# A change to a kernel

A Trainium2 kernel in raw Bass. Each change is traced through the code before it is run; then its result is given, and at the end why.

## The inputs

From the reference program:

~~~python
D_MODEL = 1024
BATCH = 1
SEQ = 256
DEPTH = 1
GRID_W = 64
CTX_LEN = 256
ATT_HEADS = 16
ATT_KV_HEADS = 4
ATT_HEAD_DIM = 64
ATT_GROUP = ATT_HEADS // ATT_KV_HEADS
WINDOW = 128
ATT_BLOCK = 128
ROPE_BASE = 10000.0
ATT_SCALE = ATT_HEAD_DIM ** -0.5
ML_HEADS = 4
ML_QK_DIM = 128
ML_V_DIM = 256
ML_CHUNK = 128
D_FF = 2816
CONV_W = 3
EPS = 1e-6
NEG_INF = -1e30
ATT_Q_W = ATT_HEADS * ATT_HEAD_DIM
ATT_KV_W = ATT_KV_HEADS * ATT_HEAD_DIM
ML_QK_W = ML_HEADS * ML_QK_DIM
ML_V_W = ML_HEADS * ML_V_DIM
ML_GATE_W = 2 * 2 * ML_HEADS
IN_SPLITS = (ATT_Q_W, ATT_KV_W, ATT_KV_W, ML_QK_W, ML_QK_W, ML_V_W, ML_V_W, ML_GATE_W, D_MODEL, D_MODEL)
IN_W = ATT_Q_W + 2 * ATT_KV_W + 2 * ML_QK_W + 2 * ML_V_W + ML_GATE_W + 2 * D_MODEL
DEPTH_2 = 2
HEAD_DIM = 64
H_FOX = 8
H_SB = 8
N_HEADS = H_FOX + H_SB
MIX_WIDTH = N_HEADS * HEAD_DIM
ATTN_IN = 3 * MIX_WIDTH + H_FOX
CONV_WIDTH = D_MODEL
CONV_K = 3
FFN_CONV_K = 3
Q_BLOCK = 128
N_ATTN = (DEPTH_2 + 1) // 2
def setup_inputs(seed=0):
    out = dict(first_inputs(seed))
    for name, value in second_inputs(seed + 1).items():
        if name != "x":
            out[name + "_2"] = value
    return out
def setup_inputs(seed=0):
    import zlib
    import numpy as np
    out = dict(_drawn_inputs(seed))
    spreads = {}
    factors = {'norm1_w': 8.0,
     'q_norm_w': 8.0,
     'k_norm_w': 8.0,
     'attn_sink': 8.0,
     'ml_norm_w': 25.28,
     'norm2_w': 7.335,
     'conv_b': 7.72,
     'attn_norm_2': 2.929,
     'fox_q_gain_2': 23.746,
     'fox_k_gain_2': 8.0,
     'sb_q_gain_2': 39.201,
     'sb_k_gain_2': 35.077,
     'conv_norm_2': 8.0,
     'ffn_norm_2': 8.0}
    for name, (base, spread) in spreads.items():
        noise = np.random.default_rng([zlib.crc32(name.encode()), seed]).standard_normal(out[name].shape)
        drawn = base * np.exp(spread * noise) if base else spread * noise
        out[name] = jnp.asarray(drawn.astype(out[name].dtype))
    for name, factor in factors.items():
        out[name] = (out[name] * factor).astype(out[name].dtype)
    return out
~~~

## The kernel

This version passes the check below. Parts that the changes do not touch are left out, as marked.

~~~python
import concourse.bass as bass
from concourse import mybir
from contextlib import ExitStack
import numpy as np
P = 128
D = 1024
KC = D // P
T = 256
HD = 64
FF = 2816
NF = FF // P
RING = 6
NEG = -1e30
EPS = 1e-6
W_IN_JOBS = (["mk"] * 4 + ["mq"] * 4 + ["mv"] * 4 + ["ak"] * 2 + ["mv"] * 4 + ["av"] * 2 + ["aq"] * 8 + ["mo"] * 8
# ... lines 16 to 19 left out
S_OUT2 = S_ATT2 + 24
S_FFN2 = S_OUT2 + KC
S_CONV = S_FFN2 + 3 * NF
S_FFN3 = S_CONV + 4 * KC
S_END = S_FFN3 + 3 * NF
# ... lines 25 to 32 left out
    for _, _behind, _count in MOD_BATCHES:
        if _behind == _s:
            STREAM += [("mod", _n + _i) for _i in range(_count)]
            _n += _count
STREAM += [("w", s) for s in range(S_BRANCH, S_END)]
# ... lines 38 to 43 stand in the diff
    late = n - held_of(first) + 1
    if i <= late:
        return first + (0 if i == 0 else (ups + 1) * i - 1) + j
    return first + (ups + 1) * late - 1 + ups + ups * (i - late - 1) + j
def down_block(first, ups, n, i):
# ... lines 49 to 60 left out
C_IDENT, C_ONES, C_MASKA, C_SELQ = 0, 128, 256, 384
# ... lines 62 to 67 left out
PC = {}
# ... lines 69 to 75 left out
A_KT, A_QT, A_V, A_AK, A_AV, A_AQ, A_MO, A_WORK = 0, 2048, 3072, 7168, 8192, 9216, 11264, 13312
A_END = A_WORK + 3584
GATE_P = 100
def build(nc, xc_d, ccol_d, params_d, const_d, const1_d, const2_d, wgate_d, wf_d, stream_d, out_d):
# ... lines 80 to 82 left out
    with ctx:
# ... lines 84 to 91 left out
        Hh = sb("Hh", [P, KC, 2 * T], f32r)
        Hl = sb("Hl", [P, KC, 2 * T], f32r)
# ... lines 94 to 99 left out
        MOD = sb("mod", [P, KC, 2, 2])
        MODB = sb("modb", [P, 4 * KC])
        SC = sb("sc", [P, 2 * KC])
        SM = sb("sm", [P, 344])
# ... lines 104 to 106 left out
        PS = ctx.enter_context(nc.psum_tensor("ps", [P, 8, 512], f32))
        ident = K0[:, C_IDENT:C_IDENT + P]
        ones = K0[:, C_ONES:C_ONES + P]
        maskA = K0[:, C_MASKA:C_MASKA + P]
        def pr(name, a=0, b=None, rows=slice(None)):
            lo, hi = PC[name]
# ... lines 113 to 127 left out
        sq = ar(A_V, 4096).rearrange("p (k t) -> p k t", k=KC)
        work = ar(A_WORK, 3584)
        n_v, n_y, n_t, n_r = (work[:, 512 * i:512 * i + 512] for i in range(4))
        h32 = work[:, 2048:3072].rearrange("p (s t) -> p s t", s=4)
        epsc = SM[:, 0:1]
# ... lines 133 to 161 left out
        rest_done = [sem("rest_by_gpsimd"), sem("rest_by_vector")]
        blk_done = sem("blk_done")
# ... lines 164 to 169 left out
        S = {n: sem(n) for n in (
# ... lines 171 to 179 left out
            "sect_t", "mod_t", "mod_copy", "ss_ready", "gates_ps", "u_t", "st_done", "bc_done", "qk_done", "pv_done", "rot_done", "rstd_bc", "sc_done",
# ... lines 181 to 185 left out
        def _(sp):
            def load(r, m=None):
                if r >= RING:
# ... lines 189 to 191 left out
                    elif m is None:
# ... lines 193 to 195 left out
                src = stream_d[r] if m is None else stream_d[bass.ds(r + RING * m, 1)].rearrange("a p n -> p (a n)")
# ... lines 197 to 219 left out
        def _(pool):
# ... lines 221 to 226 left out
            def rest(s, m=None):
                pool.wait_ge(hi_done, s + 1 if m is None else s + 1 + RING * m)
# ... lines 229 to 236 left out
            while s < S_END:
# ... lines 238 to 243 left out
                    s += RING * LOOPS[starts[0]]
                else:
                    if s == S_ATT2:
                        pool.wait_ge(S["att_out"], 8)
# ... lines 248 to 253 stand in the diff
        gp_bank, gp_after, gp_before = [], [], []
        _own, _n = [], {"a": 0, "v": 0}
        for q, kind in enumerate(W_IN_JOBS):
            if kind in ("mv", "av"):
# ... lines 258 to 292 left out
        def held_pair(first, n, i):
            if first == S_BRANCH or i < n - 2:
                return dh[:, i % 2, :], dl[:, i % 2, :]
            return Hh[:, KC - n + i, T:2 * T], Hl[:, KC - n + i, T:2 * T]
        DOWN = {S_BRANCH: 0, S_FFN1: KC, S_FFN2: KC + NF, S_CONV: KC + 2 * NF, S_FFN3: 2 * KC + 2 * NF}
# ... lines 298 to 326 left out
        f_P = [work[:, 384 * i:384 * i + 384] for i in range(3)]
        f_PT = [work[:, 1152:1536]] + [ar(6912 + 384 * i, 384) for i in range(3)]
        cfk, cfq, selr = Hh[:, 1, T:2 * T], Hh[:, 2, T:2 * T], Hh[:, 3, T:T + 8]
        identr, maskr = Hh[:, 0, T:T + P], Hh[:, 0, T + P:2 * T]
# ... lines 331 to 336 stand in the diff
        spread2 = KX[:, C2_N:2 * C2_N]
        def fin_out(i):
            return PS[:, 4 + i % 2, T:2 * T] if i < 8 else PS[:, 0 if i < 12 else i % 2, 0:T]
# ... lines 340 to 347 stand in the diff
            def mm3(out, lh, ll, rh, rl, start, stop):
                pe.matmul(out, lh, rh, start=start, stop=False, skip_group_check=True)
                pe.matmul(out, lh, rl, start=False, stop=False, skip_group_check=True)
                return pe.matmul(out, ll, rh, start=False, stop=stop, skip_group_check=True)
            def w(s, k):
                return whi[:, s % RING, k * P:(k + 1) * P], wlo[:, s % RING, k * P:(k + 1) * P]
            def product_t(s, out, c0, n, norm=None, att=False):
                for k in range(KC):
                    if att:
                        pe.wait_ge(S["t_lo"], KC + k + 1)
# ... lines 358 to 364 stand in the diff
                    if norm is not None:
                        pe.wait_ge(S["hl_done"], HU[norm] + k + 1)
                    wide = min(width, 512)
                    for half in range(width // wide):
                        cols = slice(width * c + wide * half, width * c + wide * half + wide)
                        wh_, wl_ = whi[:, s % RING, cols], wlo[:, s % RING, cols]
                        for tt, (out, first) in at(half):
                            tok = slice(tt * P, tt * P + P)
                            pe.matmul(out, Hh[:, k, tok], wh_, start=k == 0 and first, stop=False,
                                      skip_group_check=True)
                            pe.matmul(out, Hl[:, k, tok], wh_, start=False, stop=False, skip_group_check=True)
                            mm = pe.matmul(out, Hh[:, k, tok], wl_, start=False, stop=k == KC - 1,
                                           skip_group_check=True)
                mm.then_inc(blk_done, 1)
            def product_k(s, rh, rl, first, last):
# ... lines 380 to 382 left out
                mm.then_inc(blk_done, 1)
            def product_k_pair(sa, a, sb_, b):
                for n in range(KC):
                    out = PS[:, n // 2, (n % 2) * T:(n % 2) * T + T]
                    mm = mm3(out, *w(sa, n), *a, False, False)
                    if n == KC - 1:
                        mm.then_inc(blk_done, 1)
                    mm = mm3(out, *w(sb_, n), *b, False, True)
# ... lines 391 to 404 stand in the diff
                r = RAW_OF_MOD[n]
                wait_raw(pe, r)
                for half in range(2):
                    j = 2 * s + half
# ... lines 409 to 411 left out
                if n == 8:
                    pe.wait_ge(s_k0, 16)
                    pe.wait_ge(S["sq_sum"], KC - 1)
                    pe.matmul(PS[:, 1, :], ones, sq[:, 0, :], start=True, stop=True).then_inc(S["ss_ready"], 1)
# ... lines 416 to 444 left out
            for k in range(KC):
                pe.wait_ge(S["hl_done"], 2 * k + 2)
                mm = mm3(PS[0:GATE_P, 2, :], wgh[:, k, :], wgl[:, k, :], Hh[:, k, :], Hl[:, k, :],
# ... lines 448 to 450 left out
                for q in range(2):
                    mm = mm3(PS[:, q, :], *w(q, k), Hh[:, k, :], Hl[:, k, :], k == 0, k == KC - 1)
                    if k == KC - 1:
                        mm.then_inc(blk_done, 1)
            def gp_job(q):
                kind, bank = W_IN_JOBS[q], gp_bank[q]
                if gp_before[q] is not None:
# ... lines 458 to 603 left out
            def att_scores(st):
# ... lines 605 to 619 left out
                for half in range(2):
                    pe.matmul(PS[:, banks[half], cols], identm, maskm[qt], start=False, stop=True,
                              skip_group_check=True).then_inc(S["sc_done"], 1)
# ... lines 623 to 631 left out
            def att_values(b):
# ... lines 633 to 635 left out
                for kt in range(4):
                    for half in range(2):
                        kv = 2 * (b // 4) + half
                        mm = pe.matmul(PS[HD * half:HD * half + HD, 6, 0:T], avN[:, kt, HD * kv:HD * kv + HD],
                                       a_PT[b % 2][:, half, kt, :, :].rearrange("p q n -> p (q n)"),
                                       start=kt == 0, stop=kt == 3, skip_group_check=True)
                mm.then_inc(S["av_done"], 1)
            def att_recips(b):
                pe.wait_ge(S["recip"], b + 1)
                for qt in range(2):
                    for half in range(2):
                        u = 4 * b + 2 * qt + half
                        mm = pe.matmul(PS[HD * half:HD * half + HD, 6, T + P * qt:T + P * qt + P],
                                       rinv[:, u:u + 1].broadcast_to((P, HD)), ident, start=True, stop=True,
                                       skip_group_check=True)
# ... lines 651 to 692 left out
            def ffn(f, norm):
                nf = FFN_STARTS.index(f)
                base = DOWN[f]
                def step(i, m=None):
                    def v(n, per):
                        return n if m is None else n + per * m
                    for j in range(2):
                        s = up_block(f, 2, NF, i, j)
                        pe.wait_ge(rest_done[0], v(REST_COUNT[s], 4))
                        if i >= 2 and j == (1 if f == S_FFN1 else 0):
                            pe.wait_ge(S["down_lo"], v(base + i - 1, 2))
# ... lines 704 to 711 stand in the diff
                        s = down_block(f, 2, NF, i - 1)
                        pe.wait_ge(rest_done[1], v(REST_COUNT[s], 2))
                        pe.wait_ge(S["down_lo"], v(base + i, 2))
                        product_k(s, dh[:, (i - 1) % 2, :], dl[:, (i - 1) % 2, :], i == 1, False)
                step(0)
                step(1)
                with pe.Fori(0, LOOPS[f]) as m:
# ... lines 719 to 723 left out
            sumsq(1)
            ffn(S_FFN1, 1)
            sumsq(2)
# ... lines 727 to 743 left out
            for k in range(KC):
                wait_rest(pe, S_ATT2 + k)
                product_n(S_ATT2 + k, D, k, lambda half: [(tt, (PS[:, 2 * tt + half, :], True)) for tt in range(2)],
                          norm=2)
# ... lines 748 to 754 left out
            def forget_gates():
                pe.wait_ge(S["wg_lo"], 2)
                for k in range(KC):
                    mm = mm3(PS[0:8, 7, 0:T], wfh[:, k, :], wfl[:, k, :], Hh[:, k, 0:T], Hl[:, k, 0:T],
# ... lines 759 to 770 left out
            def sb_later(h):
                pe.wait_ge(S["sb_sp"], 2 * h + 2)
                pe.wait_ge(S["sb_spm"], h + 1)
                bank = 2 + h % 2
                pe.matmul(PS[:, bank, 0:T], tri, sbS[h % 2][:, 0:T], start=True, stop=False, skip_group_check=True)
                pe.matmul(PS[:, bank, P:T], ones, sbS[h % 2][:, T:T + P], start=False, stop=True,
                          skip_group_check=True)
                pe.matmul(PS[:, bank, T:T + P], tri, sbS[h % 2][:, T:T + P], start=False, stop=True,
                          skip_group_check=True).then_inc(S["r_done"], 1)
# ... lines 780 to 783 left out
            def sb_values(b):
# ... lines 785 to 787 left out
                bank = out_bank(b)
# ... lines 789 to 797 left out
            def fox_scores(h):
                rows, b = half_of(h)
                bank = 2 + h % 2
# ... lines 801 to 807 left out
                for qt, cols in enumerate(FOX_Q):
                    n = P * (qt + 1)
                    out = PS[:, bank, cols]
                    pe.matmul(out, sel.broadcast_to((P, P)), cfk[:, 0:n], start=True, stop=False,
                              skip_group_check=True)
                    pe.matmul(out, cfq[:, P * qt:P * qt + P], sel.broadcast_to((P, n)), start=False, stop=False,
                              skip_group_check=True)
                    pe.matmul(PS[:, bank, cols.stop - P:cols.stop], identr, maskr, start=False, stop=False,
                              skip_group_check=True)
                    pe.matmul(out, q2[rows, 8 + 2 * b, P * qt:P * qt + P], q2[rows, 9 + 2 * b, 0:n],
                              start=False, stop=True, skip_group_check=True).then_inc(S["fs_done"], 1)
# ... lines 819 to 828 left out
            def fox_values(b):
                pe.wait_ge(S["fox_pt"], 2 * b + 2)
                bank = out_bank(4 + b)
                for half in range(2):
                    v = slice(HD * (2 * b + half), HD * (2 * b + half) + HD)
                    pe.matmul(PS[HD * half:HD * half + HD, bank, 0:T], v2[:, 0, v], f_PT[(2 * b + half) % 4][:, 0:T],
                              start=True, stop=False, skip_group_check=True)
                for half in range(2):
                    v = slice(HD * (2 * b + half), HD * (2 * b + half) + HD)
                    mm = pe.matmul(PS[HD * half:HD * half + HD, bank, P:T], v2[:, 1, v],
                                   f_PT[(2 * b + half) % 4][:, T:T + P], start=False, stop=True,
                                   skip_group_check=True)
                mm.then_inc(S["fv_done"], 1)
            def out_half(n, half):
                wait_rest(pe, S_OUT2 + n)
# ... lines 844 to 848 left out
                for m in range(4 * half, 4 * half + 4):
                    mm = mm3(PS[:, m // 2, (m % 2) * T:(m % 2) * T + T], *w(S_OUT2 + n, m), *out_rows(n),
                             n == 0 and m % 2 == 0, False)
                if half == 1:
                    mm.then_inc(blk_done, 1)
# ... lines 854 to 893 left out
            for n in (4, 5):
                wait_rest(pe, S_OUT2 + n)
                pe.wait_ge(S["t2_lo"], n + 1)
                product_k(S_OUT2 + n, *out_rows(n), False, False)
            for n in (6, 7):
                wait_rest(pe, S_OUT2 + n)
            pe.wait_ge(S["t2_lo"], 8)
            product_k_pair(S_OUT2 + 6, out_rows(6), S_OUT2 + 7, out_rows(7))
            ffn(S_FFN2, 3)
            for i in range(KC):
                for j in range(3):
                    s, m = up_block(S_CONV, 3, KC, i, j), 3 * i + j
                    wait_rest(pe, s)
                    if m >= 4:
                        pi, pj = divmod(m - 4, 3)
# ... lines 909 to 916 stand in the diff
                    down(S_CONV, 3, KC, i - 1)
            last_downs(S_CONV, 3, KC)
            ffn(S_FFN3, 5)
        @block.scalar
        def _(act):
            nxt = [0]
            def split_hi(s, m=None):
                r = RAW_OF_W[s]
                if m is None:
                    wait_raw(act, r)
                    if s >= RING:
                        act.wait_ge(blk_done, s - RING + 1)
                else:
                    act.wait_ge(raw_in[r % RING], 16 * (r // RING + 1) + 16 * m)
                    act.wait_ge(blk_done, s - RING + 1 + RING * m)
                act.activation(whi[:, s % RING, :], raw[:, r % RING, :], ACT.Copy).then_inc(hi_done, 1)
            def splits_upto(s):
                while nxt[0] < min(s + 1, S_END):
                    split_hi(nxt[0])
                    nxt[0] += 1
            act.preload_act_table_set("silu_and_others")
# ... lines 938 to 942 left out
            def squares(n):
                width = 2 * T if n == 0 else T
                for k in range(KC):
                    if n == 0:
                        if k % 4 == 0:
                            act.wait_ge(s_x[k // 4], 16)
                    else:
# ... lines 950 to 958 stand in the diff
            def norm_hi(n, u, shift=None):
                act.wait_ge(S["h32_done"], HU[n] + u + 1)
                k, v = divmod(u, 2) if n == 0 else (u, 0)
                out = Hh[:, k, v * T:v * T + T]
                if shift is None:
                    act.activation(out, h32[:, u % 4, :], ACT.Copy).then_inc(S["hh_done"], 1)
                else:
                    act.activation(out, h32[:, u % 4, :], ACT.Identity, bias=shift).then_inc(S["hh_done"], 1)
            act.preload_act_table_set("natural_log_exp_and_others")
# ... lines 968 to 972 left out
            splits_upto(1)
            act.wait_ge(S["mod_ready"], 1)
            for u in range(2 * KC):
# ... lines 976 to 978 left out
                act.activation(Hh[:, k, v * T:v * T + T], sq[:, k, v * T:v * T + T], ACT.Identity,
                               bias=MOD[:, k, 0, v:v + 1], scale=SC[:, u:u + 1]).then_inc(S["hh_done"], 1)
                if u % 4 == 3 and u < 15:
                    splits_upto(2 + u // 4)
            act.wait_ge(S["gate_add"], 1)
            splits_upto(RING - 1)
            def evac(q):
                kind, bank = W_IN_JOBS[q], gp_bank[q]
                if kind != "mv" or q in (MV_A, MV_B):
                    act.wait_ge(blk_done, q + 1)
                if kind == "mk":
                    if q == 0:
                        act.wait_ge(S["wg_lo"], 1)
                    act.activation(kT[:, q, :], PS[:, bank, :], ACT.Copy, scale=float(P) ** -0.5)\
                       .then_inc(S["evac_a"], 1)
                elif kind == "mq":
                    act.activation(qT[:, q - 4, :], PS[:, bank, 0:T], ACT.Copy).then_inc(S["evac_a"], 1)
# ... lines 996 to 1002 left out
                elif kind in ("mo", "ga", "gm"):
# ... lines 1004 to 1008 left out
                    act.activation(dst, PS[:, bank, 0:T], ACT.Sigmoid if kind == "ga" else ACT.Copy)\
                       .then_inc(S["evac_a"], 1)
                elif kind in ("ak", "aq"):
# ... lines 1012 to 1017 left out
                    act.activation(sqr[i % 2][:, 0:n], PS[:, bank, 0:n], ACT.Square).then_inc(S["qk_sq"], 1)
                splits_upto(splittable(q))
# ... lines 1020 to 1024 left out
            act.activation(gl[fl], gl[fl], ACT.Exp, scale=-1.0).then_inc(S["gate_act"], 1)
            act.wait_ge(S["gate_act"], 2)
            act.activation(gl[fl], gl[fl], ACT.Ln, bias=1.0).then_inc(S["gate_act"], 1)
# ... lines 1028 to 1038 left out
            for i, (rows, bank, n) in enumerate(((4, 7, 2 * T), (16, 6, T))):
# ... lines 1040 to 1044 left out
                act.activation(y, y, ACT.Exp, scale=-0.5).then_inc(S["row_act"], 1)
            for h in range(5):
                if h < 4:
# ... lines 1048 to 1050 left out
                    for d in range(2):
                        for c in range(2):
                            r = 32 * d + h
                            act.activation(p_ctx(h)[:, d, T * c:T * c + T], PS[:, 4, T * d:T * d + T], ACT.Exp,
                                           bias=uT[:, 2 + c, r:r + 1]).then_inc(S["ctx_exp"], 1)
# ... lines 1056 to 1067 left out
            act.activation(ms_y, mss, ACT.Ln, bias=epsc, scale=1.0 / T).then_inc(S["ml_act"], 1)
            act.wait_ge(S["ml_act"], 1)
            act.activation(ms_y, ms_y, ACT.Exp, scale=-0.5).then_inc(S["ml_act"], 1)
            act.preload_act_table_set("sigmoid_and_others")
            act.activation(ar(A_MO, 2048), ar(A_MO, 2048), ACT.Sigmoid).then_inc(S["sig_done"], 1)
            act.wait_ge(S["pv_done"], 4)
            for i in range(KC + 2):
                if i < KC:
                    evac(GA + i)
                if i >= 2:
                    j = i - 2
                    act.wait_ge(S["ml_m32"], j + 1)
                    act.activation(Hh[:, j, T:2 * T], PS[:, 6 + j % 2, 0:T], ACT.Copy).then_inc(S["t_hi"], 1)
            act.preload_act_table_set("natural_log_exp_and_others")
            for st in range(STEPS + 3):
                if st < STEPS:
                    for half in range(2):
# ... lines 1085 to 1088 left out
                        act.activation(a_P[u % 4], PS[:, SCORE_BANKS[st % 2][half], :], ACT.Exp, bias=nmx[:, u:u + 1],
                                       accum_out=rsum[:, u:u + 1]).then_inc(S["att_exp"], 1)
                        act.activation(esk[:, u:u + 1], nmx[:, u:u + 1], ACT.Exp, bias=pr("sink", u, u + 1))\
# ... lines 1092 to 1100 left out
            splits_upto(S_BRANCH + RING - 1)
            for i in range(KC):
                act.wait_ge(S["att_out"], i + 1)
                act.activation(Hh[:, i, 0:T], attT[:, i, :], ACT.Copy).then_inc(S["t_hi"], 1)
            act.preload_act_table_set("sigmoid_and_others")
            act.activation(ar(A_V + 2048, 2048), ar(A_V + 2048, 2048), ACT.Sigmoid).then_inc(S["sig_done"], 1)
            for i in range(KC):
                act.wait_ge(S["mix_y"], 3 * i + 3)
                if i >= 2:
                    act.wait_ge(blk_done, down_block(S_BRANCH, 2, KC, i - 2) + 1)
                act.activation(dh[:, i % 2, :], PS[:, 4 + 2 * (i % 2), 0:T], ACT.Copy).then_inc(S["down_hi"], 1)
# ... lines 1112 to 1122 stand in the diff
                squares(n)
                rsqrt_start(n)
                for u in range(KC):
                    norm_hi(n, u, None if shift is None else shift(u))
            def ffn(f):
                nf, base = FFN_STARTS.index(f), DOWN[f]
                act.preload_act_table_set("silu_and_others")
                splits_upto(f + 5)
                def step(i, m=None):
                    def v(n, per):
                        return n if m is None else n + per * m
                    def splits(s):
                        if m is None:
                            splits_upto(s + RING)
# ... lines 1137 to 1139 left out
                    for j in range(2):
                        tc = TC[slot][j]
                        if f == S_FFN1:
                            act.wait_ge(blk_done, v(up_block(f, 2, NF, i, j) + 1, RING))
# ... lines 1144 to 1148 left out
                        bias = cwb[:, slot, 6 + j:7 + j] if f == S_FFN1 else 0.0
                        act.activation(tc, PS[:, 4 + 2 * slot + j, 0:T], ACT.Identity, bias=bias,
                                       scale=cwb[:, slot, 3 * j:3 * j + 1]).then_inc(S["centre"], 1)
# ... lines 1152 to 1157 left out
                    if 2 <= i < NF - 2:
                        act.wait_ge(blk_done, v(down_block(f, 2, NF, i - 2) + 1, RING))
# ... lines 1160 to 1170 left out
                splits_upto(f + 3 * NF + 3)
            norm(1, lambda u: MODB[:, 8 + u:9 + u])
# ... lines 1173 to 1175 left out
            norm(2)
            def row_rsqrt(g):
                act.wait_ge(S["st_done"], 10 + 4 * g + 4)
                act.activation(rr2[0][0:8, :], PS[0:8, g % 2, 0:T], ACT.Ln, bias=epsc[0:8], scale=1.0 / HD)\
                   .then_inc(S["row_act"], 1)
                act.wait_ge(S["row_act"], 4 + 2 * g + 1)
                act.activation(rr2[0][0:8, :], rr2[0][0:8, :], ACT.Exp, scale=-0.5).then_inc(S["row_act"], 1)
            for k in range(KC):
                splits_upto(S_ATT2 + k + RING)
            def sb_logs(h):
# ... lines 1186 to 1191 left out
                act.activation(L, L, ACT.Exp, scale=-1.0).then_inc(S["sb_l"], 1)
                act.wait_ge(S["sb_l"], 3 * h + 2)
                act.activation(L, L, ACT.Ln, bias=1.0).then_inc(S["sb_l"], 1)
# ... lines 1195 to 1200 left out
            def fox_exps(h):
# ... lines 1202 to 1204 left out
                for qt, cols in enumerate(FOX_Q):
                    u = 2 * h + qt
                    act.activation(f_P[h % 3][:, cols], PS[:, 2 + h % 2, cols], ACT.Exp, bias=foxnm[:, u:u + 1],
                                   accum_out=foxsum[:, u:u + 1]).then_inc(S["fox_exp"], 1)
            for j in range(18):
# ... lines 1210 to 1223 left out
                if j < 16:
                    act.wait_ge(blk_done, S_ATT2 + KC + j + 1)
# ... lines 1226 to 1230 left out
                    if j == 4:
# ... lines 1232 to 1234 left out
                        act.activation(fr[1][0:8, :], fr[1][0:8, :], ACT.Exp, scale=-1.0).then_inc(S["f_act"], 1)
                        act.wait_ge(S["f_act"], 2)
                        act.activation(fr[1][0:8, :], fr[1][0:8, :], ACT.Ln, bias=1.0).then_inc(S["f_act"], 1)
                    splits_upto(S_ATT2 + KC + j + RING)
            for h in range(1, 12):
                if h < 8:
                    fox_exps(h)
                if h == 3:
# ... lines 1243 to 1250 stand in the diff
            splits_upto(S_CONV + 5)
            for i in range(KC):
                first = up_block(S_CONV, 3, KC, i, 0)
                act.wait_ge(S["mix_cu"], 6 * i + 1)
# ... lines 1255 to 1257 left out
                splits_upto(first + RING)
                act.wait_ge(S["mix_cu"], 6 * i + 2)
                if i >= 2:
                    act.wait_ge(S["down_lo"], DOWN[S_CONV] + i - 1)
                act.activation(mixT[i % 2], PS[:, 4 + (3 * i + 1) % 4, 0:T], ACT.Copy, scale=pr("mixw", 3 * i + 2, 3 * i + 3))\
                   .then_inc(S["mix_t"], 1)
                act.wait_ge(S["mix_cu"], 6 * i + 6)
                if 2 <= i < KC - 2:
                    act.wait_ge(blk_done, down_block(S_CONV, 3, KC, i - 2) + 1)
                splits_upto(first + 1 + RING)
                act.activation(held_pair(S_CONV, KC, i)[0], PS[:, 4 + (3 * i + 2) % 4, 0:T], ACT.Copy).then_inc(S["down_hi"], 1)
                splits_upto(first + (3 if 1 <= i <= KC - held_of(S_CONV) else 2) + RING)
            splits_upto(S_FFN3 + 3)
            norm_late(5, lambda k: pr("fnorm1", k, k + 1))
            ffn(S_FFN3)
        @block.vector
        def _(dve):
# ... lines 1275 to 1280 left out
            dve.memset(epsc, EPS).then_inc(S["small"], 1)
# ... lines 1282 to 1299 left out
            def newton(v, y, t, r, ss, scale, ready, wait_y):
                wait_y(1)
                link(dve.tensor_scalar(v, ss, scale, EPS, ALU.mult, ALU.add))
                wait_y(2)
                link(dve.scalar_tensor_tensor(t, v, -0.5, y, ALU.mult, ALU.mult))
                link(dve.tensor_tensor(t, t, y, ALU.mult))
                dve.scalar_tensor_tensor(r, t, 1.5, y, ALU.add, ALU.mult).then_inc(ready, 1)
            def first_norm():
                for k in range(1, KC):
# ... lines 1309 to 1311 left out
                    dve.tensor_tensor(sq[:, 0, :], sq[:, 0, :], sq[:, k, :], ALU.add).then_inc(S["sq_sum"], 1)
                dve.wait_ge(S["ss_ready"], 1)
                newton(n_v, n_y, n_t, n_r, PS[:, 1, :], 1.0 / D, S["newton"],
                       lambda x: dve.wait_ge(S["y0_done"], x))
                dve.wait_ge(S["newton"], 1)
                for k in range(KC):
                    dve.tensor_tensor(sq[:, k, :], X[:, k, :], n_r, ALU.mult).then_inc(S["x_unit"], 1)
                dve.wait_ge(s_par, 16)
                mod_finish()
                for u in range(2 * KC + 1):
                    if u < 2 * KC:
# ... lines 1323 to 1327 left out
                        dve.tensor_scalar(PS[:, 5, T * (u % 2):T * (u % 2) + T], sq[:, k, v * T:v * T + T],
                                          SC[:, u:u + 1], MOD[:, k, 0, v:v + 1], ALU.mult, ALU.add)\
                           .then_inc(S["h32_done"], 1)
                    if u >= 1:
                        k, v = divmod(u - 1, 2)
                        dve.wait_ge(S["hh_done"], u)
                        dve.wait_ge(S["h32_done"], u)
                        dve.tensor_tensor(Hl[:, k, v * T:v * T + T], PS[:, 5, T * ((u - 1) % 2):T * ((u - 1) % 2) + T],
                                          Hh[:, k, v * T:v * T + T].bitcast(f32), ALU.subtract)\
# ... lines 1337 to 1343 stand in the diff
                    if u < KC:
                        if u >= 4:
                            dve.wait_ge(S["hl_done"], HU[n] + u - 3)
                        dve.scalar_tensor_tensor(h32[:, u % 4, :], X[:, u, 0:T], scale(u), n_r[:, 0:T],
                                                 ALU.mult, ALU.mult).then_inc(S["h32_done"], 1)
                    if u >= 1:
                        w_ = u - 1
                        dve.wait_ge(S["hh_done"], HU[n] + w_ + 1)
                        hi = Hh[:, w_, 0:T].bitcast(f32)
                        if shift is None:
                            dve.tensor_tensor(Hl[:, w_, 0:T], h32[:, w_ % 4, :], hi, ALU.subtract)\
                               .then_inc(S["hl_done"], 1)
                        else:
                            dve.scalar_tensor_tensor(Hl[:, w_, 0:T], h32[:, w_ % 4, :], shift(w_), hi,
# ... lines 1358 to 1392 left out
            def evac(q):
                kind, bank = W_IN_JOBS[q], gp_bank[q]
                if kind == "mv" and q in (MV_A, MV_B):
                    dve.wait_ge(blk_done, q + 1)
# ... lines 1397 to 1399 left out
                elif kind == "av" and q > AV:
                    dve.wait_ge(blk_done, q + 1)
                    dve.tensor_copy(avN[:, 2:4, :].rearrange("p t n -> p (t n)"), PS[:, 3, :])\
                       .then_inc(S["evac_v"], 1)
                elif kind == "ak":
# ... lines 1405 to 1407 left out
                    dve.scalar_tensor_tensor(turned_cos[q - AK], PS[:, bank, 0:T], pr("kn"), cos, ALU.mult, ALU.mult)
                    dve.tensor_scalar(akT[:, q - AK, :], PS[:, bank, :], pr("kn"), None, ALU.mult)\
# ... lines 1410 to 1507 left out
            def ml_norms():
                dve.wait_ge(S["ml_sq"], 8)
                newton(ms_v, ms_y, ms_t, ms_r, mss, 1.0 / T, S["ml_norm"], lambda x: dve.wait_ge(S["ml_act"], x))
# ... lines 1511 to 1572 left out
            for i in range(KC):
                dve.wait_ge(S["t_hi"], KC + i + 1)
                dve.wait_ge(S["att_out"], i + 1)
                dve.tensor_tensor(Hl[:, i, 0:T], attT[:, i, :], Hh[:, i, 0:T].bitcast(f32), ALU.subtract)\
                   .then_inc(S["t_lo"], 1)
            dve.wait_ge(S["sig_done"], 2)
            for i in range(KC):
                pm, pa = (PS[:, 4 + 2 * (i % 2) + j, 0:T] for j in range(2))
                y = work[:, 1536 + 256 * (i % 2):1792 + 256 * (i % 2)]
                dve.wait_ge(blk_done, up_block(S_BRANCH, 2, KC, i, 1) + 1)
# ... lines 1583 to 1591 left out
            def wait_sums(n, last, k):
                if k < KC - 2:
                    dve.wait_ge(S["sums_out"], 3 * (n - 1) + k // 2 + 1)
                else:
                    dve.wait_ge(blk_done, last + 1)
            def add_to_x(n, last, gate=None):
                for k in range(KC):
                    wait_sums(n, last, k)
                    acc = PS[:, k // 2, (k % 2) * T:(k % 2) * T + T]
                    done = S["fin"] if n == 6 else S["x_ready"]
                    if gate is None:
# ... lines 1603 to 1606 left out
            def add_and_norm_late(n, last, scale):
                for k in range(KC + 1):
                    if k < KC:
                        wait_sums(n, last, k)
                        acc = PS[:, k // 2, (k % 2) * T:(k % 2) * T + T]
                        dve.tensor_tensor(X[:, k, 0:T], acc, X[:, k, 0:T], ALU.add).then_inc(S["x_ready"], 1)
                    if k >= 1:
                        w_ = k - 1
                        dve.wait_ge(S["x_ready"], 8 * (n - 1) + w_ + 1)
                        dve.wait_ge(S["hh_done"], HU[n] + w_ + 1)
                        dve.scalar_tensor_tensor(Hl[:, w_, 0:T], X[:, w_, 0:T], scale(w_),
# ... lines 1618 to 1624 stand in the diff
                nf = FFN_STARTS.index(f)
                base = DOWN[f]
                cw = FFP[f][0]
                gate = 1 if f == S_FFN1 else 0
                copies = NF * nf
                def copy_taps(i, m=None):
                    lo = PC[cw][0] + 8 * i
                    src = PR[:, lo:lo + 8] if m is None else PR[:, bass.ds(lo + 16 * m, 8)]
                    dve.tensor_copy(cwb[:, i % 2, :], src).then_inc(S["cw_copy"], 1)
                def rest(s, m=None):
                    dve.wait_ge(hi_done, s + 1 if m is None else s + 1 + RING * m)
                    dve.tensor_tensor(wlo[:, s % RING, :], raw[:, RAW_OF_W[s] % RING, :],
                                      whi[:, s % RING, :].bitcast(f32), ALU.subtract).then_inc(rest_done[1], 1)
                def step(i, m=None):
                    def v(n, per):
                        return n if m is None else n + per * m
# ... lines 1641 to 1643 left out
                    for j in range(2):
                        u, tc = PS[:, 4 + 2 * slot + j, :], TC[slot][j]
                        if f != S_FFN1:
                            dve.wait_ge(blk_done, v(up_block(f, 2, NF, i, j) + 1, RING))
                            dve.tensor_tensor(u[:, 0:T], u[:, 0:T], n_r[:, 0:T], ALU.mult).then_inc(S["scaled"], 1)
# ... lines 1649 to 1653 left out
                        for n, (lo, hi, src) in enumerate(parts):
# ... lines 1655 to 1657 left out
                            dve.scalar_tensor_tensor(tc[:, lo:hi], u[:, src:src + hi - lo],
                                                     cwb[:, slot, 3 * j + 1 + n:3 * j + 2 + n], tc[:, lo:hi],
                                                     ALU.mult, ALU.add).then_inc(S["conv"], 1)
                    dve.wait_ge(S["conv"], v(4 * NF * nf + 4 * i + 4, 8))
                    if m is not None or i + 2 < NF:
# ... lines 1663 to 1667 left out
                    hi, lo = held_pair(f, NF, i)
                    dve.tensor_tensor(lo, h, hi.bitcast(f32), ALU.subtract).then_inc(S["down_lo"], 1)
# ... lines 1670 to 1680 left out
            norm(1, lambda u: sc2[:, u:u + 1], lambda u: MODB[:, 8 + u:9 + u])
# ... lines 1682 to 1687 left out
            norm(2, lambda u: pr("anorm", u, u + 1))
            def row_rstd(g):
                dve.wait_ge(S["st_done"], 10 + 4 * g + 4)
                newton(rr2[1][0:8, :], rr2[0][0:8, :], fr[2][0:8, :], rr2[2 + g][0:8, :], PS[0:8, g % 2, 0:T],
# ... lines 1692 to 1743 left out
            def out_lo(n):
                dve.wait_ge(S["t2_hi"], n + 1)
                hi, lo = out_rows(n)
                dve.tensor_tensor(lo, PS[:, 6 + n % 2, 0:T], hi.bitcast(f32), ALU.subtract).then_inc(S["t2_lo"], 1)
# ... lines 1748 to 1765 left out
            dve.wait_ge(blk_done, S_ATT2 + KC)
# ... lines 1767 to 1813 left out
            for i in range(KC):
# ... lines 1815 to 1817 left out
                dve.wait_ge(blk_done, first + 1)
                dve.tensor_tensor(c_, c_, n_r[:, T:2 * T], ALU.mult).then_inc(S["mix_cu"], 1)
                dve.wait_ge(blk_done, first + 2)
# ... lines 1821 to 1828 left out
                dve.wait_ge(blk_done, first + 3)
                dve.tensor_tensor(b_, b_, n_r[:, 0:T], ALU.mult).then_inc(S["mix_cu"], 1)
                dve.wait_ge(S["mix_cu"], 6 * i + 5)
                dve.tensor_tensor(b_, b_, t, ALU.mult).then_inc(S["mix_cu"], 1)
                dve.wait_ge(S["down_hi"], DOWN[S_CONV] + i + 1)
                hi, lo = held_pair(S_CONV, KC, i)
                dve.tensor_tensor(lo, b_, hi.bitcast(f32), ALU.subtract).then_inc(S["down_lo"], 1)
# ... lines 1836 to 1855 left out
def layout(inp):
# ... lines 1857 to 1904 left out
    def put(name, a):
        lo, hi = PC[name]
# ... lines 1907 to 1979 left out
~~~

## The check

Each version is built for the chip and then run in the instruction-level simulator with its race detector on. The run must end, and the outputs must be finite and agree with the reference within bounds. A version can fail by a data race, a semaphore race, a deadlock, NaN or inf, wrong values, a read of memory that it has not written, or a refusal by the build. The simulator fills memory that was never written with NaN and refuses most reads of bytes that still belong to an earlier tile.

## Change 1, to the kernel above

~~~diff
--- before.py
+++ after.py
@@ -38,6 +38,7 @@
 RAW_OF_W = {s: r for r, (kind, s) in enumerate(STREAM) if kind == "w"}
 RAW_OF_MOD = {n: r for r, (kind, n) in enumerate(STREAM) if kind == "mod"}
 FFN_STARTS = (S_FFN1, S_FFN2, S_FFN3)
+LATE_STARTS = {S_FFN2 + 2: 3, S_CONV + 2: 4, S_FFN3 + 2: 5}
 def held_of(first):
     return 3 if first == S_BRANCH else 4
 def up_block(first, ups, n, i, j):
@@ -248,6 +249,8 @@
                         pool.wait_ge(S["x_ready"], 8)
                         pool.dma_start(KX[:, 0:C2_N], const2_d).then_inc(s_kx2, 16)
                         pool.dma_start(ar(A_MO, KC * 8), wf_d).then_inc(s_wf, 16)
+                    if s in LATE_STARTS:
+                        pool.wait_ge(S["x_ready"], 8 * LATE_STARTS[s])
                     if not BY_VECTOR[s]:
                         rest(s)
                     s += 1
@@ -331,6 +334,8 @@
         foxnm, foxsum, foxinv = SM[:, 292:308], SM[:, 308:324], SM[:, 324:340]
         FOX_Q = (slice(0, P), slice(P, P + T))
         def out_rows(n):
+            if n >= 6:
+                return [x[:, n - 5, T:2 * T] for x in (Hh, Hl)]
             return [x[:, (n + 4) % KC, T:2 * T] if n < 4 else x[:, n - 4, 0:T] for x in (Hh, Hl)]
         tri = KX[:, C2_TRI:C2_TRI + 128]
         strict = KX[:, C2_MS:C2_MS + 384]
@@ -340,8 +345,10 @@
         def fin_before(i):
             return i - 1 if i < 13 else i - 2
         LATE = 3
-        def ss_bank(n):
-            return 1 if n == 0 else 4 if n < LATE else 3
+        def ss_out(n):
+            if n == 0:
+                return PS[:, 1, :]
+            return PS[:, 4, 0:T] if n < LATE else PS[:, 7, T:2 * T]
         FFP = {S_FFN1: ("cw0", 0), S_FFN2: ("cw1", 1), S_FFN3: ("cw2", 2)}
         @block.tensor
         def _(pe):
@@ -358,7 +365,12 @@
                     if norm is not None:
                         pe.wait_ge(S["hl_done"], HU[norm] + (2 * k + 2 if norm == 0 else k + 1))
                     mm = mm3(out, *w(s, k), Hh[:, k, c0:c0 + n], Hl[:, k, c0:c0 + n], k == 0, k == KC - 1)
-                mm.then_inc(blk_done, 1)
+                    if k == KC - 1:
+                        mm.then_inc(blk_done, 1)
+                    if norm is not None and norm >= LATE and k == KC - 3:
+                        sumsq(norm, 0, KC - 2)
+                if norm is not None and norm >= LATE:
+                    sumsq(norm, KC - 2, KC)
             def product_n(s, width, k0, at, norm=None):
                 for c in range(D // width):
                     k = k0 + c
@@ -391,14 +403,13 @@
                     if n % 2 == 1 and n < KC - 1:
                         mm.then_inc(S["sums_out"], 1)
                 mm.then_inc(blk_done, 1)
-            def sumsq(n):
-                width, bank = (2 * T if n == 0 else T), ss_bank(n)
-                if n >= LATE:
-                    pe.wait_ge(S["x_ready"], 8 * n)
-                for k in range(KC):
+            def sumsq(n, lo=0, hi=KC):
+                for k in range(lo, hi):
                     pe.wait_ge(S["sq_ready"], 8 * n + k + 1)
-                    mm = pe.matmul(PS[:, bank, 0:width], ones, sq[:, k, 0:width], start=k == 0, stop=k == KC - 1)
-                mm.then_inc(S["ss_ready"], 1)
+                    mm = pe.matmul(ss_out(n), ones, sq[:, k, 0:T], start=k == 0, stop=k == KC - 1,
+                                   skip_group_check=True)
+                    if k == KC - 1:
+                        mm.then_inc(S["ss_ready"], 1)
             pe.wait_ge(S["silu_c"], 1)
             for n in range(MOD_FIRST):
                 k, s = divmod(n, 2)
@@ -704,8 +715,6 @@
                         elif i >= 2:
                             pe.wait_ge(S["conv"], v(4 * NF * nf + 4 * (i - 2) + 2 * j + 2, 8))
                         product_t(s, PS[:, 4 + 2 * (i % 2) + j, 0:T], 0, T, norm if (i, j) == (0, 0) else None)
-                        if (i, j) == (0, 0) and norm >= LATE:
-                            sumsq(norm)
                     if 1 <= i <= NF - held_of(f):
                         if i == 1 and m is None:
                             pe.wait_ge(S["newton"], norm + 1)
@@ -909,8 +918,6 @@
                         pe.wait_ge(*((S["cu_c"], pi + 1), (S["mix_cu"], 6 * pi + 4),
                                      (S["down_lo"], DOWN[S_CONV] + pi + 1))[pj])
                     product_t(s, PS[:, 4 + m % 4, 0:T], 0, T, 4 if m == 0 else None)
-                    if m == 0:
-                        sumsq(4)
                 if i == 1:
                     pe.wait_ge(S["newton"], 5)
                 if 1 <= i <= KC - held_of(S_CONV):
@@ -950,9 +957,9 @@
                         act.wait_ge(S["x_ready"], 8 * (n - 1) + k + 1)
                     act.activation(sq[:, k, 0:width], X[:, k, 0:width], ACT.Square).then_inc(S["sq_ready"], 1)
             def rsqrt_start(n):
-                width, bank = (2 * T if n == 0 else T), ss_bank(n)
+                width = 2 * T if n == 0 else T
                 act.wait_ge(S["ss_ready"], n + 1)
-                act.activation(n_y[:, 0:width], PS[:, bank, 0:width], ACT.Ln, bias=epsc, scale=1.0 / D)\
+                act.activation(n_y[:, 0:width], ss_out(n), ACT.Ln, bias=epsc, scale=1.0 / D)\
                    .then_inc(S["y0_done"], 1)
                 act.wait_ge(S["y0_done"], 2 * n + 1)
                 act.activation(n_y[:, 0:width], n_y[:, 0:width], ACT.Exp, scale=-0.5).then_inc(S["y0_done"], 1)
@@ -1112,11 +1119,11 @@
                 splits_upto(up_block(S_BRANCH, 2, KC, i, 1) + RING)
             splits_upto(S_FFN1 + 3)
             def norm_late(n, scale):
-                act.preload_act_table_set("natural_log_exp_and_others")
                 for k in range(KC):
                     act.wait_ge(S["x_ready"], 8 * (n - 1) + k + 1)
                     act.activation(Hh[:, k, 0:T], X[:, k, 0:T], ACT.Copy, scale=scale(k)).then_inc(S["hh_done"], 1)
                     act.activation(sq[:, k, 0:T], X[:, k, 0:T], ACT.Square).then_inc(S["sq_ready"], 1)
+                act.preload_act_table_set("natural_log_exp_and_others")
                 rsqrt_start(n)
             def norm(n, shift=None):
                 act.preload_act_table_set("natural_log_exp_and_others")
@@ -1243,8 +1250,7 @@
                     out_hi(3)
                 if h in (5, 7, 9, 11):
                     out_hi(4 + (h - 5) // 2)
-            for i in range(KC):
-                splits_upto(S_OUT2 + i + RING)
+            splits_upto(S_FFN2 + 3)
             norm_late(3, lambda k: pr("fnorm0", k, k + 1))
             ffn(S_FFN2)
             norm_late(4, lambda k: pr("cnorm", k, k + 1))
@@ -1337,7 +1343,7 @@
                            .then_inc(S["hl_done"], 1)
             def norm(n, scale, shift=None):
                 dve.wait_ge(S["ss_ready"], n + 1)
-                newton(n_v[:, 0:T], n_y[:, 0:T], n_t[:, 0:T], n_r[:, 0:T], PS[:, ss_bank(n), 0:T],
+                newton(n_v[:, 0:T], n_y[:, 0:T], n_t[:, 0:T], n_r[:, 0:T], ss_out(n),
                        1.0 / D, S["newton"], lambda x: dve.wait_ge(S["y0_done"], 2 * n + x))
                 dve.wait_ge(S["newton"], n + 1)
                 for u in range(KC + 1):
@@ -1618,7 +1624,7 @@
                                                  Hh[:, w_, 0:T].bitcast(f32), ALU.mult, ALU.subtract)\
                            .then_inc(S["hl_done"], 1)
                 dve.wait_ge(S["ss_ready"], n + 1)
-                newton(n_v[:, 0:T], n_y[:, 0:T], n_t[:, 0:T], n_r[:, 0:T], PS[:, ss_bank(n), 0:T],
+                newton(n_v[:, 0:T], n_y[:, 0:T], n_t[:, 0:T], n_r[:, 0:T], ss_out(n),
                        1.0 / D, S["newton"], lambda x: dve.wait_ge(S["y0_done"], 2 * n + x))
                 dve.wait_ge(S["newton"], n + 1)
             def ffn(f):
~~~

### Trace

1. The hunks, in order.
- New `LATE_STARTS` has keys S_FFN2+2, S_CONV+2 and S_FFN3+2, with values 3, 4 and 5.
- The gpsimd loop gains a wait on `x_ready` (24, 32, 40) at those blocks.
- `out_rows(6)` and `out_rows(7)` move from rows 2, 3 columns 0:T to rows 1, 2 columns T:2T of Hh and Hl.
- `ss_bank` becomes `ss_out`. Late norms move from bank 3 to bank 7, columns T:2T.
- `product_t` calls `sumsq` in two parts for norms 3, 4 and 5.
- `sumsq` takes lo and hi, and loses the wait on `x_ready` 8n.
- The two old `sumsq` calls (ffn, conv) go.
- `rsqrt_start` and the two `newton` calls read `ss_out(n)`.
- `norm_late` preloads its table set after the squares.
- The scalar splits before norm 3 stop at S_FFN2+3. Before, they ran to S_OUT2+13 = S_FFN2+5.

2. Can the new gpsimd wait close a cycle? At S_FFN2+2 it needs `x_ready` 24, the eight adds of `add_and_norm_late(3)`. Those need `sums_out` and `blk_done` from the OUT2 pair, whose weight rests are all earlier blocks on the gpsimd queue. For k ≥ 1 the vector loop also waits `hh_done`, which the scalar engine raises in `norm_late(3)`. The scalar engine first runs `splits_upto(S_FFN2 + 3)`. Its last split needs `blk_done` ≥ S_FFN2+3-6+1 = S_FFN2-2 = S_OUT2+6, reached before the pair. Its raw slot was last held by S_OUT2+5. Nothing there needs the rest of S_FFN2+2. The same count holds for S_CONV+2 (32) and S_FFN3+2 (40), where every block of the previous phase has a lower index.

3. Could a key fall among blocks skipped by `s += RING * LOOPS[...]`? The looped steps begin at i = 2, and `up_block` gives f + 3*2 - 1 = f+5. The keys are f+2, before it. The exact start of the skipped range is in left-out lines, but no printed wait places it at f+2.

4. Does the scalar engine now stop too early for some consumer? After S_FFN2+3 come `norm_late(3)` and then `splits_upto(f + 5)` in `ffn`. `rsqrt_start(3)` needs `ss_ready` 4, which needs only PE block S_FFN2, already split. Blocks f, f+1, f+2 and f+3 feed steps 0 and 1. The first down is f+4, after them. FFN3 already ran with `splits_upto(S_FFN3 + 3)` and the same `ffn`. Whether the vector engine takes the rest of S_FFN2+4 before its adds lies in left-out lines.

5. The removed splits also ordered memory. Their last wait was `blk_done` ≥ S_FFN2, so no `Hh[:, k, 0:T]` write of norm 3 could precede the end of the pair. Now `norm_late(3)` writes row k after `x_ready` 16+k+1, and the add for k < 6 waits `sums_out` 6+k//2+1, raised in the middle of the pair. Old rows 2 and 3 would have been overwritten while later columns n still read them. The new rows 1 and 2 in T:2T are outside every 0:T write. Rows 0 and 1 in 0:T (n = 4, 5) are read by blocks issued before the pair. The Trainium skill's TensorE page states that matmuls complete in program order, so `sums_out` covers those reads. This closes.

6. Are the new places free when `out_hi(6)` and `out_hi(7)` write them? `cfk` is Hh row 1 T:2T and `cfq` is Hh row 2 T:2T, both read by `fox_scores(h)` for h up to 7. The scalar loop calls `out_hi(6)` at h = 9 and `out_hi(7)` at h = 11, after `fox_exps(7)`. That function reads `foxnm` and the bank filled by the h = 7 matmuls, whose final one raises `fs_done`. `cfk` and `cfq` are then dead. For Hl rows 1 and 2 in T:2T no printed reader exists in that phase. `held_pair` uses rows 6 and 7 there, with n = 8 or 22 and i ≥ n-2. `out_rows(0..3)` uses rows 4 to 7. No overlap shows.

7. `norm_late(3)` also writes `sq[:, k, 0:T]` earlier than before. sq starts at arena 3072, and its row 7 covers 6656 to 6912 in 0:T. `f_PT` slots begin at 6912, so they do not meet. The PE passed `t2_lo` 8 before the pair, so all PE attention reads precede `sums_out`, and the scalar writes follow `x_ready` 17.

8. `sumsq` inside block S_FFN2: k = 0..5 of the product run to bank 4. After k == KC-3 = 5 come six ones-matmuls waiting `sq_ready` 25..30, then product k = 6, 7 and `blk_done`, then two matmuls waiting 31 and 32, the second raising `ss_ready` to 4. Squares and hi parts alternate on the scalar engine, and each needs only `x_ready`. No step waits on `ss_ready` before that. `sumsq` is defined after `product_t` but before any call with norm ≥ 3. Norms 1 and 2 still call `sumsq(n)` over 0..8, one increment each. Norm 0 keeps its own matmul into bank 1, and `ss_out(0)` is that full bank.

9. The start flag of k = 0 clears written bits over bank 7 only. The open product group is in bank 4, and for conv m = 0 also bank 4. The next group in bank 7 starts its own `start=True` after the sum's last matmul, so no partial sum is lost. The later clear leaves the data of T:2T in place.

10. Bank 7 before the sum: at n = 3 its last readers are `out_hi(7)` and `out_lo(7)` through `PS[:, 6 + n % 2, 0:T]`, ordered by `t2_lo` 8. At n = 4 the last use is i = 21, slot 1, j = 1. At n = 5 it is m = 23 (4+23%4 = 7). Those values become the held down inputs; the waits inside the final downs are left out, but the downs must have their lo parts. The dropped `x_ready` wait guarded accumulator bank 3, no longer written here. Downs into banks 0 to 3 still come after `newton`.

11. Bank 7 after the sum: who else touches it while it is read? The scalar Ln and the vector `tensor_scalar` of `newton` read T:2T. The PE writes 0:T of bank 7 for i = 1, j = 1 (block f+3), and in conv at m = 3. Before that write only the gpsimd rest count is waited on. `pe.wait_ge(S["newton"], norm + 1)` comes after both j of step 1, and after m = 3..5 in conv. So no semaphore orders the f+3 matmuls after these reads. The bytes differ: columns 256:512 against 0:256. The skill's PSUM page says that different addresses in one bank and quadrant still collide, but only if accessed at the same time.

12. How far apart are they? After `ss_ready` the PE runs f+1 and f+2, 48 matmuls of 256 columns, about 109 ns each at best by the skill's warm gap formula, thus at least about 5 µs. The table load was issued before the `ss_ready` wait. One Ln over 256 columns and one 256-wide vector read follow, each under 1 µs. Even with the whole 2.66 µs table switch after `ss_ready`, both reads end before f+3. The conv case has blocks m = 1, 2 between, the same distance. Byte overlap is absent and simultaneous access is unlikely. A detector that demands a semaphore per bank would object, which the printed lines do not decide.

13. The table move: Copy and Square now run under the previous set. The skill calls copy filler in every set. The build also inserts missing loads. Values do not change.

14. Weighing: the deadlock, overwrite and accumulation suspicions close on printed waits. The riskiest new access is the bank 7 T:2T read against the f+3 product in the same bank. Disjoint columns and two intervening blocks separate them, not a semaphore. The forecast is a pass, with a PSUM bank conflict as the main alternative.

Verdict before the run: it passes the check (chance of passing: 64 in 100).

### Result

The version failed with a data race.

~~~text
PsumBankConflict: PSUM bank conflict (core 0): PE WRITE(ps) and the earlier DVE READ(ps) both use PSUM bank 7, partitions 0-31, and nothing orders them: the earlier instruction is DVE instruction #799 and engine PE is only synchronized with DVE instructions through #798.
Prior Instruction I-11746 : DVE TensorScalarPtr wait:S[y0_done]>=7 out=[dt.float32@arena_set+13312:[[16896, 128], [1, 256]]] in=[dt.float32@ps_set+3840:[[4096, 128], [1, 256]], 0.0009765625, 0.000001] op0=AluOpType.mult reverse0=False op1=AluOpType.add reverse1=False apply_transpose=False is_tensor_scalar_addr=False is_scalar_tensor_tensor=False is_tensor_tensor_scan=False negate_second_output=False  update:S[v_chain]++1
Current Instruction I-6129 :  PE Matmult wait:S[rest_by_gpsimd]>=160 out=[dt.float32@ps_set+3584:[[4096, 128], [1, 256]]] in=[dt.float32r@Hh_set:[[4096, 128], [1, 256]], dt.float32r@whi_set+3072:[[6144, 128], [1, 128]]] start_tensor_calc=True stop_tensor_calc=False tile_size=(128, 128) tile_position=(0, 0) 
  Fi
~~~

## Trying a fix

Step 11 found this: the DVE read, `y0_done>=7` at `ps_set+3840`, is `newton`'s first, on bank 7; the PE write at `ps_set+3584` is block f+3. Bank order is required before it, so the existing `newton` wait belongs there; conv's m = 3 likewise. The message is cut.

~~~diff
--- before.py
+++ after.py
@@ -715,8 +715,8 @@
                         elif i >= 2:
                             pe.wait_ge(S["conv"], v(4 * NF * nf + 4 * (i - 2) + 2 * j + 2, 8))
+                        if (i, j) == (1, 1) and m is None:
+                            pe.wait_ge(S["newton"], norm + 1)
                         product_t(s, PS[:, 4 + 2 * (i % 2) + j, 0:T], 0, T, norm if (i, j) == (0, 0) else None)
                     if 1 <= i <= NF - held_of(f):
-                        if i == 1 and m is None:
-                            pe.wait_ge(S["newton"], norm + 1)
                         s = down_block(f, 2, NF, i - 1)
                         pe.wait_ge(rest_done[1], v(REST_COUNT[s], 2))
@@ -918,7 +918,7 @@
                         pe.wait_ge(*((S["cu_c"], pi + 1), (S["mix_cu"], 6 * pi + 4),
                                      (S["down_lo"], DOWN[S_CONV] + pi + 1))[pj])
+                    if m == 3:
+                        pe.wait_ge(S["newton"], 5)
                     product_t(s, PS[:, 4 + m % 4, 0:T], 0, T, 4 if m == 0 else None)
-                if i == 1:
-                    pe.wait_ge(S["newton"], 5)
                 if 1 <= i <= KC - held_of(S_CONV):
                     down(S_CONV, 3, KC, i - 1)
~~~

The `newton` increment follows the vector read, which itself waits for the scalar Ln through `y0_done`, so both bank 7 reads precede the write. The sum is complete after the first block, and `newton` needs nothing from f+3 or m = 3, so no cycle appears. The moved waits still precede the downs. The remaining risk is a later fault, in left-out lines or around norms 4 and 5, that this message hid. Chance of passing: 87 in 100.

The patched version passed the check.

The passing run confirms that waiting for `newton` before the (1, 1) product and before m == 3 orders the bank 7 reads; the conv hunk was not tested alone, and the patched version was not run on a chip. It cures the fault. It gives up the overlap of those two products with `newton`; at norm 1 it adds no order, since `hl_done` already follows `newton`. The rest of the change stays.

## Why change 1 failed

The deciding rule is on the Trainium skill's PSUM page: guard by bank × quadrant, not by address. Before the change the sum sat in bank 3, which no up product writes, and the `newton` wait before the downs into banks 0 to 3 protected it.

A chip is harmed only if the two accesses overlap in time. Two blocks of products lie between them, so whether they ever overlap is unclear and not run.

The trace in hindsight. The forecast was wrong at steps 12 and 14, not for want of finding the pair. Step 11 had it exactly: "So no semaphore orders the f+3 matmuls after these reads." Step 12 then let elapsed time stand for order and left the detector's view as something "the printed lines do not decide". Its count of 48 matmuls holds, but a duration orders nothing for a race detector.

The check as stated runs with the race detector on and fails a version for a data race. That, the rule by bank × quadrant and the place of the `newton` wait after both products of step 1 settled the case before the run. Step 14 ranked as a mere alternative what step 11 had already shown.

Step 11 also named the conv case at m = 3. The failing version has the same gap there, though the printed message reports only the one at f+3; the patched version closes both.

To carry over. When a change moves a PSUM result into another bank, list every access to that bank in the same 32-partition quadrants, reads as well as writes and whatever the columns, and require semaphore order, direct or through a chain, between any two of them on different engines; disjoint columns and estimated time do not count as order.
